# A change to a kernel

A Trainium2 kernel in raw Bass. Each change is traced through the code before it is run; then its result is given, and at the end why.

## The inputs

From the reference program:

~~~python
D_MODEL = 1024
BATCH = 1
SEQ = 1024
DEPTH = 1
DEC_BATCH = 8
DEC_SEQ = 4
PAST_LEN = 8192
PAGE_SIZE = 128
S5_WIDTH = D_MODEL // 4
S5_GROUP = 16
S5_GROUPS = S5_WIDTH // S5_GROUP
S5_STATE = 64
S5_DT_MIN = 1e-3
S5_DT_MAX = 1e-1
RW_WIDTH = D_MODEL // 2
RW_HEAD = 64
RW_HEADS = RW_WIDTH // RW_HEAD
RW_DECAY_LORA = 32
RW_AAA_LORA = 32
RW_GATE_LORA = 64
RW_COLS = 3 * RW_WIDTH + RW_DECAY_LORA + RW_AAA_LORA + RW_GATE_LORA
RW_SPLITS = (RW_WIDTH, 2 * RW_WIDTH, 3 * RW_WIDTH, 3 * RW_WIDTH + RW_DECAY_LORA,
             3 * RW_WIDTH + RW_DECAY_LORA + RW_AAA_LORA)
RW_GN_EPS = 1e-5 * RW_HEAD
HG_WIDTH = D_MODEL // 4
HG_HEAD = 64
HG_HEADS = HG_WIDTH // HG_HEAD
HG_CHUNK = 16
HG_GATE_FLOOR = 1e-30
N_BRANCH = 3
IN_COLS = S5_WIDTH + RW_COLS + 4 * HG_WIDTH + N_BRANCH * D_MODEL
D_FF = 256 * ((8 * D_MODEL // 3 + 255) // 256)
CONV_W = 3
RMS_EPS = 1e-6
F32 = jnp.float32
kernel_name = 'hybrid_s5_rwkv7_hgrn2_convffn_step'
~~~

The reference program's inputs, by name, type and shape:

~~~text
x_prompt: float32 [1, 1024, 1024]
x_sample: float32 [8, 4, 1024]
c_prompt: float32 [1, 1024]
c_sample: float32 [8, 1024]
state_s5: float32 [1, 8, 16, 64, 2]
state_rwkv_shift: float32 [1, 8, 1664]
state_rwkv: float32 [1, 8, 8, 64, 64]
state_hgrn: float32 [1, 8, 4, 64, 64]
state_ffn_conv: float32 [1, 8, 2, 5632]
w_ada: float32 [1, 1024, 6144]
b_ada: float32 [1, 6144]
g_mix: float32 [1, 1024]
g_ffn: float32 [1, 1024]
w_in: float32 [1, 1024, 6016]
s5_lambda_re: float32 [1, 16, 64]
s5_lambda_im: float32 [1, 16, 64]
s5_log_dt: float32 [1, 16]
s5_b_re: float32 [1, 16, 64, 16]
s5_b_im: float32 [1, 16, 64, 16]
s5_c_re: float32 [1, 16, 16, 64]
s5_c_im: float32 [1, 16, 16, 64]
s5_d: float32 [1, 256]
s5_w_glu: float32 [1, 256, 256]
s5_b_glu: float32 [1, 256]
rw_mu: float32 [1, 1664]
rw_w0: float32 [1, 512]
rw_w2: float32 [1, 32, 512]
rw_a0: float32 [1, 512]
rw_a2: float32 [1, 32, 512]
rw_g2: float32 [1, 64, 512]
rw_k_k: float32 [1, 512]
rw_k_a: float32 [1, 512]
rw_r_k: float32 [1, 8, 64]
rw_ln_w: float32 [1, 512]
rw_ln_b: float32 [1, 512]
hg_lb: float32 [1, 256]
hg_norm: float32 [1, 256]
w_lift_a: float32 [1, 256, 1024]
w_lift_b: float32 [1, 512, 1024]
w_lift_c: float32 [1, 256, 1024]
w_out: float32 [1, 1024, 1024]
w_up: float32 [1, 1024, 5632]
conv_w: float32 [1, 3, 5632]
conv_b: float32 [1, 5632]
w_down: float32 [1, 2816, 1024]
final_g: float32 [1024]
~~~

## The kernel

This version passes the check below. Parts that the changes do not touch are left out, as marked.

~~~python
import math
from contextlib import ExitStack
import concourse.bass as bass
from concourse import mybir
F32 = mybir.dt.float32
BF16 = mybir.dt.bfloat16
ALU = mybir.AluOpType
ACT = mybir.ActivationFunctionType
MUL, ADD, SUB, MAX = ALU.mult, ALU.add, ALU.subtract, ALU.max
P = 128
D = 1024
KT = D // P
# ... lines 13 to 15 left out
T = TP + TS
# ... lines 17 to 28 left out
RCH = 64
# ... lines 30 to 71 left out
def trunk(nc, I, O):
    ctx = ExitStack()
    def sb(name, shape, dt=F32):
        return ctx.enter_context(nc.sbuf_tensor(name, shape, dt))
    with ctx:
# ... lines 77 to 102 left out
        AR = 24220
        arena = sb("arena", [P, AR])
        def carve(off, *shape):
            n = math.prod(shape)
            assert off + n <= AR, (off, shape)
            a = arena[:, off:off + n]
# ... lines 109 to 112 left out
        ps = ctx.enter_context(nc.psum_tensor("ps", [P, 8, 512], F32))
        pb = [ps[:, i, :] for i in range(8)]
        sems = {}
        def sem(name):
            if name not in sems:
                sems[name] = ctx.enter_context(nc.semaphore(name))
            return sems[name]
# ... lines 120 to 181 left out
        X, XT = carve(16164, 16, RCH), carve(17188, 16, RCH)
        VB, Kt_ = carve(18212, 2, 2, 2, 4, RCH), carve(20260, 16, RCH)
        Yb, LT = carve(1065, 16, RCH), carve(3195, 16, RCH)
        LTm, Gm, Sb = carve(7332, 16, RCH), carve(8868, 16, RCH), carve(10404, 16, RCH)
        W0, U0, YT = Gm, Yb, LT
# ... lines 187 to 263 left out
        def odd_gate(i):
            return chunks[i][0] == "gate" and chunks[i][1] % 2 == 1
        def arrival(i):
            return "w_in2" if odd_gate(i) else f"w_in{i % 2}"
        def freed_by(i):
            k, c, _ = chunks[i]
            if k == "lora":
                return index[("gate", 2)]
            if k == "gate" and c < 2:
                return index[("hg", 0)]
            if k == "gate" and c != 4:
                return index[("gate", c - 2)]
            return i - 2
        loads = []
        total = {}
        for i, (k, c, _) in enumerate(chunks):
            total[arrival(i)] = total.get(arrival(i), 0) + 16 * len(wsrc(k, c))
            loads.append(total[arrival(i)])
        def wslot(i, off, n, cols):
            off += 2048 if odd_gate(i) else 0
            return W[:, i % 2, off:off + n * cols].rearrange("p (k c) -> p k c", k=n)
        def gcol(g):
            return slice(g * GW, (g + 1) * GW)
        def xrows(i):
            return P if i < 8 else TS
        def xsrc(i):
            return I["x_prompt"][0][P * i:P * (i + 1), :] if i < 8 else I["x_sample"].rearrange("n t d -> (n t) d")
        def xrow(i):
            return Y[0:P, i, 0:D] if i < 8 else xr[0:TS, 0, :]
        gst = Z[0][:, 0:T].rearrange("p (b t) -> p b t", b=3)
        gates = nc.dram_tensor("gates", [24, P, T], F32, kind="Internal").ap()
        xres = nc.dram_tensor("xres", [KT, P, T], F32, kind="Internal").ap()
        fine = fine.rearrange("p (r j t) -> p r j t", r=2, j=NJ)
        coarse = coarse.rearrange("p (r j t) -> p r j t", r=2, j=NJ)
        ctab, stab, mtab = (Y[:, 2:8, :].rearrange("p a b -> p (a b)")[:, NJ * M * i:NJ * M * (i + 1)] for i in range(3))
        res_t = sb("res_t", [P, TS])
        ldt = sb("ldt", [NJ, 2])
        pflag = sb("pflag", [P, 1])
        eps = sb("eps", [P, 1])
        flag = sb("flag", [P, 1])
        def level_at(j, l, s):
            return 10 * j + 2 * (l - 1) + s + 1
        def hg_group(n):
            return n // 6, n % 6
        def half_of(h):
# ... lines 309 to 314 stand in the diff
            return NC // 2 * (c % 2) + c // 2
        def pcol(c):
            return slice(RCH * pos(c), RCH * (pos(c) + 1))
        def lane(c):
            return 8 * (c // 8) + 4 * (c % 2) + c % 8 // 2
        def vb(c, kind):
            return VB[:, c // 8, c % 2, kind, c % 8 // 2, :]
        def col64(n):
            return slice(RCH * n, RCH * (n + 1))
        rs9 = hT[:, 0, 0:XQ]
        def in_two(x):
            return x.rearrange("p (g t) -> p g t", g=2)
        M11, M12, M21, M22 = (MG[:, 4 * a:4 * a + 4, HT * b:HT * (b + 1)] for a in range(2) for b in range(2))
        hflat = hT[:, :, :].rearrange("p a b -> p (a b)")
        MT2, MT3, MT1 = (four(hflat[:, 2112 * i:2112 * (i + 1)]) for i in range(3))
        MT4 = M12
        SM = [S124[0], [four(hflat[:, 6336 + 512 * i:6848 + 512 * i]) for i in range(3)]]
        part = [Yf[:, HT * i:HT * (i + 1)] for i in range(3)]
        def out_blocks(r):
            w = wslot(index[("out", r // 2)], 0, 8, 512)
            return [w[:, 4 * b:4 * b + 4, P * (2 * (r % 2) + a):P * (2 * (r % 2) + a + 1)]
                    for a in range(2) for b in range(2)]
        def out_product(r, x):
            return signals[index[("out", r // 2)]] + PRODUCTS * (r % 2) + x
        def blocks(r):
            w = wslot(index[("up", 2 * (r // 2))], 2048 * (r % 2), 8, 256)
            return [w[:, 4 * b:4 * b + 4, P * a:P * (a + 1)] for a in range(2) for b in range(2)]
        def product(r, x):
            return signals[index[("up", 2 * (r // 2))]] + PRODUCTS * (r % 2) + x
        def slots(r):
            return [2 * ((x - r) % 3) for x in range(3)]
        def corner(r, a, b):
            u = Uab[2 * (r % 2) + a]
            return in_two(u[:, 2 + HT * b:2 + HT * (b + 1)])
        def dec_of(u):
            return u[:, 2 + T:UL].rearrange("p (n t) -> p n t", t=LS + 2)
        def wide(b):
            return ps[:, b:b + 3, :].rearrange("p b t -> p (b t)")
        tiles = lambda x: x.rearrange("p (k c) -> p k c", c=HT)
        def down_in(half, a, b, k0, k1):
            K = down_k(half)
            return FFh[:, K * a + k0:K * a + k1, HT * b:HT * (b + 1)]
        def down_k(half):
            m0, m1 = HALVES[half]
            return (m1 - m0) // 2
# ... lines 360 to 399 left out
        def _(sp):
# ... lines 401 to 484 left out
            for u in range(3 * KT):
# ... lines 486 to 490 left out
                sp.dma_start(home, gates[KT * (u % 3) + u // 3]).then_inc(sem(f"sg_in{u % 3}"), 16)
# ... lines 492 to 538 left out
            def step(ins):
                done[0] += 1
                ins.then_inc(sem("pool_step"), 1)
                pool.wait_ge(sem("pool_step"), done[0])
# ... lines 543 to 671 left out
        def _(pe):
            readers = {}
            last_read = {}
            def take(*banks):
                for b in banks:
                    if b in last_read:
                        pe.wait_ge(sem(last_read[b][0]), last_read[b][1])
            def give(name, *banks):
                readers[name] = readers.get(name, 0) + 1
                for b in banks:
                    last_read[b] = (name, readers[name])
            def mm(out, lhsT, rhs, start=True, stop=True):
                return nc.tensor.matmul(out, lhsT, rhs, start=start, stop=stop, skip_group_check=True)
# ... lines 685 to 778 left out
            readers["xn_ready"] = KT - 1
# ... lines 780 to 920 left out
            def updates(t):
# ... lines 922 to 924 left out
                for c in range(NC):
                    for hh in range(2):
                        mm(wide(3)[half_of(hh), pcol(c)], Ktok[side(c, hh), pos(c), :], Vtok[side(c, hh), pos(c), :])
# ... lines 928 to 932 left out
            def outputs(t):
# ... lines 934 to 936 left out
                for c in range(NC):
                    for hh in range(2):
                        m = mm(wide(0)[half_of(hh), pcol(c)], Vtok[side(c, hh), pos(c), :], att[side(c, hh), pcol(c)],
# ... lines 940 to 1005 left out
            for j in range(4):
# ... lines 1007 to 1022 left out
                def gates(lo, hi):
                    for n in range(lo // KT, (hi - 1) // KT + 1):
                        gates_part(4 + 2 * j + n // 6, n % 6, max(lo - KT * n, 0), min(hi - KT * n, KT))
# ... lines 1026 to 1045 left out
                def both(bt):
                    for c in range(8 * bt, 8 * bt + 8):
                        for hh in range(2):
                            yield c, c % 2, c % 8 // 2, half_of(hh), side(c, hh)
                take(4, 5)
                for bt in range(2):
                    for c, par_, i, hp, sd in both(bt):
                        m = mm(pb[4 + par_][sd, col64(c // 2)], ARp[hp, c, 0, :], Bp[hp, c, :])
                m.then_inc(sem("la_done"), 1)
                give("la_ev", 4, 5)
                def with_a_r(src, bt, b):
                    take(b, b + 1)
                    for c, par_, i, hp, sd in both(bt):
                        m = mm(pb[b + par_][sd, P * i:P * (i + 1)], src[hp, c, :],
# ... lines 1060 to 1062 left out
                def values_b(bt):
                    take(0, 1)
                    for kind, src in ((0, Vp), (1, Bp)):
                        for c, par_, i, hp, sd in both(bt):
                            m = mm(pb[par_][sd, col64(4 * kind + i)], src[hp, c, :], idS[hp, :])
                    m.then_inc(sem("tk_done"), 1)
                    give("tk_ev", 0, 1)
                def x_turned(bt, b):
                    take(b, b + 1)
                    for c, par_, i, hp, sd in both(bt):
                        m = mm(pb[b + par_][hp, col64(i)], X[sd, pos(c), :], idS[sd, :])
                    m.then_inc(sem("tk_done"), 1)
                    give("tk_ev", b, b + 1)
                gates(0, 3)
                pe.wait_ge(sem("pads_ready"), 4 * j + 2)
                with_a_r(Bp, 0, 2)
                gates(3, 6)
                pe.wait_ge(sem("pads_ready"), 4 * j + 3)
                take(0, 1)
                for bt in range(2):
                    for c, par_, i, hp, sd in both(bt):
                        m = mm(pb[par_][sd, col64(c // 2)], Kp[hp, c, :], idS[hp, :])
                m.then_inc(sem("tk_done"), 1)
                give("tk_ev", 0, 1)
                gates(6, 8)
                with_a_r(Bp, 1, 4)
                gates(8, 11)
                pe.wait_ge(sem("la_ev"), 5 * j + 1)
                x_turned(0, 0)
                gates(11, 14)
                x_turned(1, 2)
                gates(14, 16)
                with_a_r(Kp, 0, 4)
                gates(16, 19)
                pe.wait_ge(sem("pads_ready"), 4 * j + 4)
                values_b(0)
                gates(19, 22)
                with_a_r(Kp, 1, 2)
                gates(22, 24)
                values_b(1)
                take(4, 5)
                for bt in range(2):
                    for c, par_, i, hp, sd in both(bt):
                        m = mm(pb[4 + bt][hp, col64(4 * par_ + i)], ARp[hp, c, 0, :], idS[hp, :])
                m.then_inc(sem("tk_done"), 1)
                give("tk_ev", 4, 5)
                def yy(l, s):
                    pe.wait_ge(sem("lt_ready"), level_at(j, l, s))
                    if l > 1:
                        pe.wait_ge(sem("zx_ev"), 8 * j + 2 * (l - 2) + s + 1)
                    take(2 * s, 2 * s + 1)
                    for c, par_, i, hp, sd in both(s):
                        m = mm(pb[2 * s + par_][hp, col64(i)], LT[sd, lane(c), :], X[sd, pos(c), :])
                    m.then_inc(sem("yy_done"), 1)
                    give("yy_ev", 2 * s, 2 * s + 1)
                def zt_ready(l, s):
                    pe.wait_ge(sem("yy_ev"), level_at(j, l, s))
                    if l == 1:
                        pe.wait_ge(sem("tk_ev"), 6 * j + 2 + s)
                    else:
                        pe.wait_ge(sem("zt_ev"), level_at(j, l - 1, s))
                def zx(l, s):
                    zt_ready(l, s)
                    take(2 * s, 2 * s + 1)
                    for c, par_, i, hp, sd in both(s):
                        m = mm(pb[2 * s + par_][sd, col64(4 + i)], XT[hp, lane(c), :], Yb[hp, lane(c), :])
                    m.then_inc(sem("zx_done"), 1)
                    give("zx_ev", 2 * s, 2 * s + 1)
                def xt_turned(l, s):
                    pe.wait_ge(sem("zx_ev"), 8 * j + 2 * (l - 1) + s + 1)
                    take(4, 5)
                    for c, par_, i, hp, sd in both(s):
                        m = mm(pb[4 + par_][hp, col64(4 * s + i)], X[sd, pos(c), :], idS[sd, :])
                    m.then_inc(sem("zt_done"), 1)
                    give("zt_ev", 4, 5)
                def zt(l, s):
                    zt_ready(l, s)
                    take(4 + s)
                    for c, par_, i, hp, sd in both(s):
                        m = mm(pb[4 + s][hp, col64(4 * par_ + i)], Yb[hp, lane(c), :], XT[hp, lane(c), :])
                    m.then_inc(sem("zt_done"), 1)
                    give("zt_ev", 4 + s)
                last = LEVELS - 1
                yy(1, 0)
                yy(1, 1)
                pe.wait_ge(sem("la_ev"), 5 * (j + 1))
                pe.wait_ge(sem("tk_ev"), 6 * j + 5)
                take(6, 7)
                for s in range(2):
# ... lines 1152 to 1157 stand in the diff
                        zx(l, s)
                        k = 3 * KT + 3 * (2 * (l - 1) + s)
                        gates(k, k + 3)
                        yy(l + 1, s)
                        xt_turned(l, s)
                gates(48, 52)
                zt(last, 0)
                zt(last, 1)
                pe.wait_ge(sem("cs_ready"), 2)
                ada_rows(8 + j, 7)
                pe.wait_ge(sem("tk_ev"), 6 * (j + 1))
                for s in range(2):
# ... lines 1170 to 1200 stand in the diff
                m.then_inc(sem("gm_done"), 1)
                readers["s_ready"] = 16 * j + 15
                give("s_ready", 4, 5)
                def quads(c):
                    for x in (c, c + 1):
                        for hh in range(2):
                            yield x, x % 2, half_of(hh), side(x, hh)
                def y_part(c):
                    for x, par_, hp, sd in quads(c):
                        mm(pb[2 + par_][hp, col64(x // 2)], vb(x, 0)[sd, :], KA[sd, lane(x), 1, :], c == 0, False)
                    for x, par_, hp, sd in quads(c):
                        m = mm(pb[2 + par_][hp, col64(x // 2)], U0[sd, pos(x), :], LA[sd, lane(x), 1, :], False, False)
                    return m
                def ar_part(s):
                    for c, par_, i, hp, sd in both(s):
                        m = mm(pb[par_][hp, col64(c // 2)], YT[sd, pos(c), :], LA[sd, lane(c), 1, :])
                    return m
                def y_carried(c):
                    return heads(lambda hp: mm(pb[2 + c % 2][hp, col64(c // 2)], Sb[hp, c - 1, :], ARp[hp, c, 1, :], False, True))
                gt1 = pb[1][:, 320:320 + P].rearrange("p (a t) -> p a t", a=2)
                take(2, 3)
                for c in range(0, 8, 2):
                    y_part(c)
                for c in range(1, 16):
                    par_, i = c % 2, c // 2
                    pe.wait_ge(sem("s_ready"), 16 * j + c)
                    if c == 1:
                        pe.wait_ge(sem("gm_ev"), j + 1)
                    heads(lambda hp: mm(pb[4 + par_][hp, col64(i)], Gm[hp, pos(c), :], Sb[hp, c - 1, :], False, True))\
                        .then_inc(sem("ds_done"), 1)
                    if c == 1:
                        y_part(8)
                        y_part(10)
                    elif c == 2:
                        y_part(12)
                        y_part(14).then_inc(sem("y_part"), 1)
                    elif c == 3:
                        take(0, 1)
                        ar_part(0)
                    elif c == 4:
                        ar_part(1).then_inc(sem("gm_done"), 1)
                        readers["ar_ready"] = 4 * j + 3
                        give("ar_ready", 0, 1)
# ... lines 1244 to 1250 stand in the diff
                            pe.wait_ge(sem("ar_ready"), 4 * (j + 1))
                        y_carried(2 * c - 17)
                        y_carried(2 * c - 16)
                    if c == 9:
                        take(0)
                        for x, src in enumerate((Vp, Bp, Kp)):
                            m = heads(lambda hp: mm(pb[0][hp, 64 * x:64 * x + 64], src[hp, 16, :], idS[hp, :]))
                        m.then_inc(sem("dec_done"), 1)
                        give("dec_copied", 0)
                    elif c == 10 or c == 11:
                        if c == 10:
                            take(1)
                        x, src = c - 10, (Bp, Kp)[c - 10]
                        heads(lambda hp: mm(pb[1][hp, P * x:P * (x + 1)], src[hp, 16, :],
                                            ARp[hp, 16, :, :].rearrange("p a b -> p (a b)")))
                        if c == 11:
                            heads(lambda hp: mm(pb[1][hp, 2 * P:2 * P + 64], ARp[hp, 16, 0, :], Bp[hp, 16, :]))\
                                .then_inc(sem("dec_done"), 1)
                            give("dec_made", 1)
                    elif c > 11:
                        for n in range(2 * c - 24, 2 * c - 22):
                            ts_ = slice(LS * n, LS * (n + 1))
                            m = heads(lambda hp: mm(gt1[hp, :, ts_], Sin[hp, n, :], ARp[hp, 16, :, ts_]))
                        if c == 15:
                            m.then_inc(sem("dec_done"), 1)
# ... lines 1276 to 1287 stand in the diff
                    mm(pb[0][hp, 0:64], GTs[hp, 0, :], idS[hp, :], True, False)
                    return mm(pb[0][hp, 0:64], dLK[hp, 1, 0, :], dT[hp, 0, :], False, True)
                heads(dg).then_inc(sem("dec_done"), 1)
                give("dec_copied", 0)
                pe.wait_ge(sem("dec_copied"), 3 * j + 2)
# ... lines 1293 to 1305 stand in the diff
                    mm(pb[5][hp, :], dT[hp, 1, :], Um[hp, :, :].rearrange("p a b -> p (a b)"), True, False)
                    return mm(pb[5][hp, :], dT[hp, 2, :], Vm[hp, :, :].rearrange("p a b -> p (a b)"), False, True)
                heads(dds).then_inc(sem("dds_done"), 1)
                give("dds_ev", 5)
                take(0)
                def dy(hp):
                    mm(pb[0][hp, 0:64], Ub[hp, :], dLK[hp, 0, 1, :], True, False)
# ... lines 1313 to 1319 stand in the diff
                    m = mm(pb[g][:, 0:GW], hones[:], Y[:, 2 + j, gcol(g)])
                m.then_inc(sem("sum_done"), 1)
                give("sum_ev", 0, 1, 2)
                gates(76, 84)
                pe.wait_ge(sem("ysq_ready"), j + 1)
                take(3, 4, 5)
                for g in range(G):
                    m = mm(pb[3 + g][:, 0:GW], hones[:], C2[:, gcol(g)])
                m.then_inc(sem("sum_done"), 1)
                give("sum_ev", 3, 4, 5)
                take(0, 1, 2)
                for g in range(G):
                    m = mm(pb[g][:, 0:GW], Lw[64:128, P * j:P * (j + 1)], Lx[64:128, gcol(g)])
                m.then_inc(sem("sum_done"), 1)
                give("sum_ev", 0, 1, 2)
                gates(84, 96)
                pe.wait_ge(sem("dds_ev"), j + 1)
                take(6)
                for n in range(NS):
                    m = heads(lambda hp: mm(pb[6][hp, 64 * n:64 * n + 64], Sout[hp, n, :], idS[hp, :]))
                m.then_inc(sem("so_done"), 1)
                give("rw_rows", 6)
                take(7)
                heads(lambda hp: mm(pb[7][hp, 0:64], Sb[hp, 15, :], idS[hp, :])).then_inc(sem("so_done"), 1)
                give("rw_rows", 7)
            def shift_rows(*parts):
                pe.wait_ge(sem("sho_ready"), RT)
                for b in parts:
                    take(6 + b % 2)
                    for q in range(4 if b < 3 else 1):
                        m = turn(pb[6 + b % 2][0:NSEQ, P * q:P * (q + 1)], shO[:, 4 * b + q, :])
                    m.then_inc(sem("sh_turned"), 1)
                    give("sh_rows", 6 + b % 2)
            for n in range(KT):
                i = index[("lift", n // 4)]
                if n % 4 == 0:
                    arrived(i)
                for br, (off, nk, y0) in enumerate(((0, 2, 0), (1024, 4, 2), (3072, 2, 6))):
                    b = 3 * ((3 * n + br + 1) % 2)
                    take(b, b + 1, b + 2)
                    w = wslot(i, off, nk, 512)
                    for g in range(G):
                        for k in range(nk):
                            m = mm(pb[b + g][:, 0:GW], w[:, k, P * (n % 4):P * (n % 4 + 1)], Y[:, y0 + k, gcol(g)],
                                   k == 0, k == nk - 1)
                    m.then_inc(sem("gemm_done"), 1)
# ... lines 1366 to 1415 left out
            readers["res_ev"] = 28
# ... lines 1417 to 1582 left out
        def _(act):
            done = [0]
            def step(ins):
                done[0] += 1
                ins.then_inc(sem("act_step"), 1)
                act.wait_ge(sem("act_step"), done[0])
            def copy(out, in_):
                return nc.scalar.activation(out, in_, ACT.Copy)
# ... lines 1591 to 1594 left out
            copy(cs32[:, :, 0:NSEQ], csT[:, :, :]).then_inc(sem("cs_ready"), 1)
# ... lines 1596 to 1601 left out
            def ada_copy(c, b):
# ... lines 1603 to 1606 left out
                copy(row, pb[b][:, :]).then_inc(sem("ada_ev"), 1)
# ... lines 1608 to 1636 left out
            nc.scalar.copy(V(1), V(0)).then_inc(sem("s5_fn"), 1)
# ... lines 1638 to 1676 left out
            for q, fn in enumerate((ACT.Silu, ACT.Sigmoid, ACT.Copy, ACT.Sigmoid)):
                if q == 2:
                    ring[0] += 2
                    for n in range(2 * NJ):
                        act.wait_ge(sem("e_done"), n + 1)
                        act.wait_ge(sem("ct_turned"), 4)
                        copy(SS[:, n % 2, n // 2, 1:M + 1], pb[6 + (n + 1) % 2][:, 0:M]).then_inc(sem("e_ev"), 1)
# ... lines 1684 to 1689 left out
            def save_gate(c, n, bank):
# ... lines 1691 to 1699 left out
                act.dma_start(gates[tile, :, gcol(g)], stage).then_inc(sem(f"gate_saved{u % 3}"), 16)
            def tokens(t, i, dst):
                act.wait_ge(sem("tok_done"), 2 * t + i + 1)
                copy(dst[:, :, :].rearrange("p c t -> p (c t)"), wide(0)[:, 0:TP + RCH]).then_inc(sem("tok_ev"), 1)
# ... lines 1704 to 1741 left out
            bank3 = lambda b: ps[:, b:b + 3, 0:GW]
            three = lambda x: x[:, 0:T].rearrange("p (g t) -> p g t", g=G)
            T1, T2, T3 = (z[:, 0:T] for z in Z[1:])
            for j in range(4):
# ... lines 1746 to 1751 left out
                rkv(1, 0, 1, 2)
                if j == 0:
                    act.wait_ge(sem("lora_mixed"), 2)
                    copy(cs32b[:, :, 0:NSEQ], csT[:, :, :]).then_inc(sem("cs_ready"), 1)
                act.wait_ge(sem("sum_done"), 7 * j + 1)
                nc.scalar.activation(three(WS), bank3(0), ACT.Sigmoid, bias=par("rw_w0", j)).then_inc(sem("lora_ev"), 1)
                act.wait_ge(sem("mixed"), 5 * j + 2)
                nc.scalar.activation(Y[:, 2 + j, :], KK, ACT.Square).then_inc(sem("ksq_ready"), 1)
                rkv(0, 0)
                act.wait_ge(sem("sum_done"), 7 * j + 2)
                nc.scalar.activation(three(AS), bank3(0), ACT.Sigmoid, bias=par("rw_a0", j)).then_inc(sem("lora_ev"), 1)
                act.wait_ge(sem("mixed"), 5 * j + 3)
                nc.scalar.activation(C2, CW, ACT.Exp, scale=-C_DECAY).then_inc(sem("decays"), 1)
                act.wait_ge(sem("decays"), 3 * j + 1)
                nc.scalar.activation(CW, CW, ACT.Exp, scale=C_DECAY).then_inc(sem("decays"), 1)
                nc.scalar.activation(WS, WS, ACT.Exp, scale=-C_DECAY).then_inc(sem("decays"), 1)
                rkv(0, 1)
                root(Y[:, 2 + j, :], 4 + 2 * j, 2.0 ** 30, False)
                rkv(0, 2)
                act.wait_ge(sem("sin_done"), j + 1)
                copy(Sin[:].rearrange("p a b -> p (a b)"), pb[6][:, :]).then_inc(sem("sin_ev"), 1)
                copy(X[:, :, :], idS[:, :].unsqueeze(1).to_broadcast([P, 16, RCH])).then_inc(sem("x_unit"), 1)
                rkv(2, 0, 1, 2)
                eight = lambda x, s: x[:, 8 * s:8 * s + 8, :].rearrange("p (a c) t -> p a (c t)", a=2)
                pairs = lambda b: ps[:, b:b + 2, :].rearrange("p b t -> p (b t)")
                def turned_out(n, dst, src):
                    act.wait_ge(sem("tk_done"), 6 * j + n)
                    copy(dst, src).then_inc(sem("tk_ev"), 1)
                turned_out(1, Kt_[:].rearrange("p c t -> p (c t)"), pairs(0))
                save(0)
                turned_out(2, eight(XT, 0), ps[:, 0:2, 0:256])
                turned_out(3, eight(XT, 1), ps[:, 2:4, 0:256])
                save(1)
                turned_out(4, VB[:, 0].rearrange("p a b c t -> p (a b c t)"), pairs(0))
                save(2)
                turned_out(5, VB[:, 1].rearrange("p a b c t -> p (a b c t)"), pairs(0))
                turned_out(6, LTm[:].rearrange("p c t -> p (c t)"), pairs(4))
                for l in range(1, LEVELS):
                    for s in range(2):
                        act.wait_ge(sem("yy_done"), level_at(j, l, s))
                        copy(eight(Yb, s), ps[:, 2 * s:2 * s + 2, 0:256]).then_inc(sem("yy_ev"), 1)
                    if l == 1:
                        act.wait_ge(sem("wy_done"), 3 * j + 1)
                        copy(W0[:].rearrange("p c t -> p (c t)"), ps[:, 6:8, :].rearrange("p b t -> p (b t)"))\
                            .then_inc(sem("wy_ev"), 1)
                    if l > 2:
# ... lines 1798 to 1805 stand in the diff
                copy(dT[:].rearrange("p a b -> p (a b)"), pb[0][:, 0:192]).then_inc(sem("dec_copied"), 1)
                act.wait_ge(sem("dec_done"), 7 * j + 4)
                copy(dYb, pb[5][:, 0:64]).then_inc(sem("dec_copied"), 1)
                act.wait_ge(sem("dec_done"), 7 * j + 5)
                copy(dLTm, pb[0][:, 0:64]).then_inc(sem("dec_copied"), 1)
                save(7)
                save(8)
                act.wait_ge(sem("centred"), j + 1)
                nc.scalar.activation(C2, C1, ACT.Square).then_inc(sem("ysq_ready"), 1)
                save(9)
                root(Kc, 5 + 2 * j)
                save(10)
                save(11)
                act.wait_ge(sem("rw_done"), j + 1)
                act.wait_ge(sem("so_done"), 2 * (j + 1))
                copy(SO[:, 0:8, :].rearrange("p a b -> p (a b)"), pb[6][:, :]).then_inc(sem("rw_rows"), 1)
                copy(SO[:, 8, :], pb[7][:, 0:64]).then_inc(sem("rw_rows"), 1)
            for b in range(4):
                act.wait_ge(sem("sh_turned"), b + 1)
                n = 512 if b < 3 else P
                copy(shrow2[0:NSEQ, 512 * b:512 * b + n], pb[6 + b % 2][0:NSEQ, 0:n]).then_inc(sem("sh_rows"), 1)
            for k in range(3):
                act.wait_ge(sem(f"gate_saved{k}"), 16 * 24)
            for r in range(4):
                x, y, z = slots(r)
                act.wait_ge(sem("gemm_done"), out_product(r, 1))
                if r:
                    act.wait_ge(sem("res_ev"), 7 * r)
                copy(in_two(part[0]), ps[:, x:x + 2, 0:HG]).then_inc(sem("p12_ev"), 1)
            nc.scalar.preload_act_table_set("natural_log_exp_and_others")
            halves = (slice(0, HT), slice(HT, T))
            def square(dst, k, half):
                nc.scalar.activation(dst[:, halves[half]], xT[:, k, halves[half]], ACT.Square).then_inc(sem("ysq_ready"), 1)
            def half_root(half):
                act.wait_ge(sem("sq_done"), 2 + half)
                b = 4 + 2 * half
                step(nc.scalar.activation(in_two(rstd2[:, halves[half]]), ps[:, b:b + 2, 0:HG], ACT.Ln,
                                          scale=1.0 / D, bias=eps[:]))
                nc.scalar.activation(rstd2[:, halves[half]], rstd2[:, halves[half]], ACT.Exp, scale=-0.5)\
                    .then_inc(sem("rs_ready"), 1)
            act.wait_ge(sem("acc_ready"), 2)
            square(rstd2, KT - 1, 0)
            act.wait_ge(sem("acc_ready"), 3)
            square(rstd2, KT - 1, 1)
            half_root(0)
# ... lines 1851 to 1854 left out
            for a, cols in enumerate((slice(0, HT), slice(HT, TP))):
                for k in range(KT):
                    if a and k == 4:
                        x, y, z = slots(0)
                        act.wait_ge(sem("gemm_done"), product(0, 1))
                        copy(corner(0, 0, 1), ps[:, x:x + 2, 0:HG]).then_inc(sem("p12_ev"), 1)
# ... lines 1861 to 1863 left out
            def rows_out(n):
# ... lines 1865 to 1867 left out
                copy(cvr[0:18, n % 2, :], pb[7][0:18, :]).then_inc(sem("conv_rows"), 1)
            def decode_rows(r):
# ... lines 1870 to 1872 left out
                for a in range(2):
                    u = Uab[2 * s + a]
                    src = 2 * s + a
                    copy(dec_of(u)[:, :, 0:2], pb[6][:, 16 * src:16 * src + 16].rearrange("p (n r) -> p n r", r=2))
                    copy(dec_of(u)[:, :, 2:], u[:, 2 + TP:2 + T].rearrange("p (n t) -> p n t", t=LS))\
                        .then_inc(sem("u_in"), 1)
                act.wait_ge(sem("u_in"), 2 * (r + 1))
            def state_rows(r):
# ... lines 1881 to 1883 left out
                for a in range(2):
                    u = Uab[2 * s + a]
                    src = 2 * s + a
                    copy(cob[:, src, 0:2], u[:, TP:TP + 2])
                    copy(cob[:, src, 2:18].rearrange("p (n r) -> p n r", r=2), dec_of(u)[:, :, 4:6])\
# ... lines 1889 to 1895 left out
            for half, (m0, m1) in enumerate(HALVES):
                for r in range(m0, m1):
# ... lines 1898 to 1901 left out
                    if r:
# ... lines 1903 to 1905 left out
                        copy(corner(r, 0, 1), ps[:, x:x + 2, 0:HG]).then_inc(sem("p12_ev"), 1)
# ... lines 1907 to 1911 left out
                    copy(corner(r, 0, 0), ps[:, x:x + 2, 0:HG]).then_inc(sem("p12_ev"), 1)
# ... lines 1913 to 1916 left out
                for c in range(4):
# ... lines 1918 to 1920 left out
                    copy(in_two(down_part(half)[0]), ps[:, x:x + 2, 0:HG]).then_inc(sem("p12_ev"), 1)
# ... lines 1922 to 1938 left out
        def _(dve):
            counts = {}
            v = nc.vector
            def step(ins, name="dve_step"):
                counts[name] = counts.get(name, 0) + 1
                ins.then_inc(sem(name), 1)
                dve.wait_ge(sem(name), counts[name])
            bank3 = lambda b: ps[:, b:b + 3, 0:GW]
# ... lines 1947 to 1979 left out
            for k in range(KT):
                step(tt(in_two(hT[:, k, 0:TP]), in_two(xT[:, k, 0:TP]), ps[:, 2:4, :], MUL), "xn_ready")
# ... lines 1982 to 2236 left out
            def carried(t):
# ... lines 2238 to 2243 left out
                step(v.tensor_copy(Sc[:, 0, :], u[:, pos(0)]))
                for c in range(1, NC):
                    step(stt(Sc[:, c, :], Sc[:, c - 1, :], E6[:, c:c + 1], u[:, pos(c)], MUL, ADD),
# ... lines 2247 to 2311 left out
            for j in range(4):
# ... lines 2313 to 2334 left out
                step(v.tensor_copy(PC[:, 16:16 + NS], chunked(C2)[1][:, :, LS - 1]))
                dve.wait_ge(sem("rs_ready"), 4 + 2 * j)
                step(stt(KK, KK, 2.0 ** 15, Y[:, 2 + j, :], MUL, MUL))
                for o, a, b in zip(pads(pc(0)), chunked(KK), chunked(WS)):
                    step(stt(o, a, -1.0, b, MUL, MUL))
                step(tt(AS, KK, AS, MUL))
                for o, a, b in zip(pads(Bp), chunked(AS), chunked(CW)):
                    step(tt(o, a, b, MUL))
                for _ in range(3):
                    step(v.memset(flag[:], 0.0), "pads_ready")
                step(stt(Rc, Rc, par("rw_r_k", j), Kc, MUL, MUL), "rk_ready")
                dve.wait_ge(sem("sum_done"), 7 * j + 4)
                step(v.tensor_copy(three(T2), bank3(0)), "sum_ev")
                dve.wait_ge(sem("x_unit"), j + 1)
                dve.wait_ge(sem("la_done"), 5 * j + 1)
                step(v.copy_predicated(X[:, :, :], m_l0[:].bitcast(words).unsqueeze(1).to_broadcast([P, 16, RCH]),
                                       ps[:, 4:6, :].rearrange("p b (c t) -> p (b c) t", t=RCH)), "la_ev")
                def masked(x, dst, bt, b):
                    dve.wait_ge(sem("la_done"), 5 * j + x)
                    step(tt(dst[:, 8 * bt:8 * bt + 8].rearrange("p c a t -> p c (a t)"),
                            ps[:, b:b + 2, :].rearrange("p b (c t) -> p (b c) t", t=P),
                            m_ar[:].rearrange("p a t -> p (a t)").unsqueeze(1).to_broadcast([P, 8, P]), MUL), "la_ev")
                masked(2, LA, 0, 2)
                masked(3, LA, 1, 4)
                dve.wait_ge(sem("z_ev"), z_at(3))
                dve.wait_ge(sem("sin_ev"), j + 1)
                mix(Z[3], 8 + j, Z[1][:, 0:T], pads(Vp), "mixed")
                step(v.memset(flag[:], 0.0), "pads_ready")
                masked(4, KA, 0, 4)
                masked(5, KA, 1, 2)
                for a, b in zip(chunked(T2), pads(Vp)):
                    step(tt(a, a, b, MUL))
                last = LEVELS - 1
                for l in range(1, LEVELS):
                    for s in range(2):
                        if l < last:
                            dve.wait_ge(sem("zx_done"), 8 * j + 2 * (l - 1) + s + 1)
                            x = X[:].rearrange("p (a s c) t -> p s a (c t)", a=2, s=2)[:, s]
                            step(tt(x, ps[:, 2 * s:2 * s + 2, 256:512], x, ADD), "zx_ev")
                        dve.wait_ge(sem("zt_done"), level_at(j, l, s))
                        xt = XT[:, 8 * s:8 * s + 8, :]
                        if l < last:
                            step(v.tensor_copy(xt.rearrange("p (a c) t -> p a (c t)", a=2),
                                               ps[:, 4:6, 256 * s:256 * s + 256]), "zt_ev")
                        else:
# ... lines 2380 to 2386 stand in the diff
                def carry(c):
                    step(v.tensor_scalar(Sb[:, c, :], pb[4 + c % 2][:, col64(c // 2)], PC[:, c:c + 1], None, MUL), "s_ready")
                dve.wait_ge(sem("gm_done"), 3 * j + 2)
                carry(0)
                for c in range(1, 16):
                    dve.wait_ge(sem("ds_done"), 15 * j + c)
                    carry(c)
                    if 5 <= c < 9:
                        par_, u = c % 2, (c - 5) // 2
                        if c == 5:
                            dve.wait_ge(sem("gm_done"), 3 * j + 3)
                        r = ARp[:, 8 * u + par_:8 * u + 8:2, 1, :]
                        step(tt(r, pb[par_][:, 256 * u:256 * u + 256].rearrange("p (c t) -> p c t", t=RCH), r, ADD), "ar_ready")
                dve.wait_ge(sem("dec_done"), 7 * j + 3)
                lk = pb[1][:, 0:256].rearrange("p (x a t) -> p x a t", x=2, a=2)
                step(tt(dLK[:], lk, m_ard[:].unsqueeze(1).to_broadcast([P, 2, 2, RCH]), MUL))
                step(tt(dX, pb[1][:, 256:320], m_l0[:], MUL))
                step(tt(dX, dX, idS[:], ADD))
                step(tt(dXT, dLK[:, 0, 0, :], m_lt[:, 0, :], MUL))
                step(tt(dXT, dXT, idS[:], ADD))
                step(tt(dLT, dLK[:, 0, 0, :], m_lt[:, 1, :], MUL), "dec_made")
                step(v.tensor_copy(GTs[:, :, 0:TS], pb[1][:, 320:320 + P].rearrange("p (a t) -> p a t", a=2)[:, :, 0:TS]), "dec_made")
                dve.wait_ge(sem("ry_done"), 2 * j + 1)
                y = Y[:, 2 + j, :]
                for par_ in range(2):
                    step(v.tensor_copy(y[:, 0:TP].rearrange("p (c a t) -> p a c t", a=2, t=RCH)[:, par_],
                                       pb[2 + par_].rearrange("p (c t) -> p c t", t=RCH)), "ry_ev" if par_ else "dve_step")
                seqs = m4[:, :].unsqueeze(2).to_broadcast([P, NS, RCH])
                over = lambda x: x.unsqueeze(1).to_broadcast([P, NS, RCH])
                dve.wait_ge(sem("dec_copied"), 3 * j + 1)
                step(tt(Vm[:], over(dT[:, 0, :]), seqs, MUL))
                dve.wait_ge(sem("dec_done"), 7 * j + 6)
                step(tt(dXT, pb[1][:, 0:64], dXT, ADD), "dec_made")
                dve.wait_ge(sem("dec_done"), 7 * j + 7)
                step(v.tensor_copy(Ub, pb[4][:, 0:64]))
                step(tt(Um[:], over(Ub), seqs, MUL))
                step(v.memset(flag[:], 0.0), "dec_made")
                dve.wait_ge(sem("dds_done"), j + 1)
                f8 = lambda x: x.rearrange("p c t -> p (c t)")
                step(tt(f8(Sout[:]), pb[5], f8(Sin[:]), ADD))
                step(tt(Sout[:], Sout[:], PC[:, 16:16 + NS].unsqueeze(2).to_broadcast([P, 8, RCH]), MUL), "dds_ev")
                dve.wait_ge(sem("ry_done"), 2 * (j + 1))
                y = Y[:, 2 + j, :]
                step(tt(y[:, TP:T], pb[0][:, 0:TS], GTs[:, 1, 0:TS], ADD), "ry_ev")
                dve.wait_ge(sem("sum_done"), 7 * j + 5)
# ... lines 2432 to 2505 left out
            def combined(r, x, out, a, b, op):
                dve.wait_ge(sem("gemm_done"), product(r, x))
                step(tt(out, a, ps[:, b:b + 2, 0:HG], op), "comb")
# ... lines 2509 to 2517 left out
            for r in range(4):
                x, y, z = (ps[:, b:b + 2, 0:HG] for b in slots(r))
# ... lines 2520 to 2563 left out
            def down_pair(half, c):
                K, m1 = down_k(half), HALVES[half][1]
                x, y, z = (ps[:, b:b + 2, 0:HG] for b in slots(m1 + c))
# ... lines 2567 to 2662 left out
    I = dict(zip(_INS, args[:len(_INS)]))
# ... lines 2664 to 2693 left out
~~~

## The check

Each version is built for the chip and then run in the instruction-level simulator with its race detector on. The run must end, and the outputs must be finite and agree with the reference within bounds. A version can fail by a data race, a semaphore race, a deadlock, NaN or inf, wrong values, a read of memory that it has not written, or a refusal by the build. The simulator fills memory that was never written with NaN and refuses most reads of bytes that still belong to an earlier tile.

## Change 1, to the kernel above

~~~diff
--- before.py
+++ after.py
@@ -309,6 +309,14 @@
             return slice(64 * h, 64 * h + 64)
         def low_half(h):
             return slice(64 * h, 64 * h + TS)
+        def yu_bank(c):
+            return 2 * (c % 2) + c // 8
+        def lw_pair(c, hp):
+            gap = 8868 + RCH * pos(c) - (7332 + RCH * lane(c))
+            a = 7332 + RCH * lane(c)
+            return arena[hp, a:a + 2 * gap].rearrange("p (x t) -> p x t", x=2)[:, :, 0:RCH]
+        def yu(b, x):
+            return ps[:, b:b + 2, :].rearrange("p b t -> p (b t)").rearrange("p (u x t) -> p u x t", x=2, t=RCH)[:, :, x, :]
         def side(c, h):
             return half_of(h if c % 2 == 0 else 1 - h)
         def pos(c):
@@ -1152,6 +1160,7 @@
                     for c, par_, i, hp, sd in both(s):
                         m = mm(pb[6 + par_][hp, col64(c // 2)], KA[sd, lane(c), 0, :], vb(c, 0)[sd, :])
                 m.then_inc(sem("wy_done"), 1)
+                readers["wy_ev"] = 3 * j
                 give("wy_ev", 6, 7)
                 for l in range(1, last):
                     for s in range(2):
@@ -1170,31 +1179,30 @@
                     pe.wait_ge(sem("zt_ev"), level_at(j, last, s))
                     if s == 0:
                         take(0, 1)
+                    if s == 0:
+                        take(2, 3)
+                        pe.wait_ge(sem("wy_ev"), 3 * j + 1)
                     for c, par_, i, hp, sd in both(s):
-                        m = mm(pb[par_][sd, col64(c // 2)], XT[hp, lane(c), :], LTm[hp, lane(c), :])
-                    if s:
-                        m.then_inc(sem("wy_done"), 1)
-                        give("wy_ev", 0, 1)
-                    else:
-                        take(2, 3)
-                        pe.wait_ge(sem("wy_ev"), 2 * j + 1)
-                    for c, par_, i, hp, sd in both(s):
-                        m = mm(pb[2 + par_][sd, col64(c // 2)], XT[hp, lane(c), :], W0[hp, pos(c), :])
-                m.then_inc(sem("wy_done"), 1)
+                        m = mm(pb[yu_bank(c)][sd, P * i:P * (i + 1)], XT[hp, lane(c), :], lw_pair(c, hp))
+                m.then_inc(sem("wy_done"), 2)
+                readers["wy_ev"] = 3 * j + 2
+                give("wy_ev", 0, 1)
+                readers["u0_ev"] = 2 * j + 1
                 give("u0_ev", 2, 3)
                 take(4, 5)
                 for s in range(2):
                     for c, par_, i, hp, sd in both(s):
                         mm(pb[4 + par_][hp, col64(c // 2)], Kt_[sd, pos(c), :], vb(c, 0)[sd, :], c < 2, False)
-                pe.wait_ge(sem("wy_ev"), 2 * (j + 1))
+                pe.wait_ge(sem("wy_ev"), 3 * (j + 1))
+                pe.wait_ge(sem("u0_ev"), 2 * j + 1)
                 take(0, 1)
-                gates(52, 54)
+                gates(52, 56)
                 for s in range(2):
                     for c, par_, i, hp, sd in both(s):
                         m = mm(pb[par_][hp, col64(c // 2)], YT[sd, pos(c), :], vb(c, 1)[sd, :])
                 m.then_inc(sem("gm_done"), 1)
                 give("gm_ev", 0, 1)
-                pe.wait_ge(sem("u0_ev"), j + 1)
+                pe.wait_ge(sem("u0_ev"), 2 * (j + 1))
                 for s in range(2):
                     for c, par_, i, hp, sd in both(s):
                         m = mm(pb[4 + par_][hp, col64(c // 2)], vb(c, 1)[sd, :], U0[sd, pos(c), :], False, False)
@@ -1244,7 +1252,7 @@
                     elif c == 5:
                         ada_cols(8 + j, 7)
                     elif c < 9:
-                        gates(48 + c, 49 + c if c < 8 else 58)
+                        gates(50 + c, 51 + c if c < 8 else 60)
                     else:
                         if c == 9:
                             pe.wait_ge(sem("y_part"), j + 1)
@@ -1276,12 +1284,12 @@
                             give("dec_made", 1)
                 y_carried(15).then_inc(sem("ry_done"), 1)
                 give("ry_ev", 2, 3)
-                gates(58, 60)
+                gates(60, 62)
                 pe.wait_ge(sem("dec_made"), 4 * j + 1)
                 take(5)
                 heads(lambda hp: mm(pb[5][hp, 0:64], dLT[hp, :], dX[hp, :])).then_inc(sem("dec_done"), 1)
                 give("dec_copied", 5)
-                gates(60, 62)
+                gates(62, 64)
                 pe.wait_ge(sem("dec_made"), 4 * j + 2)
                 take(0)
                 def dg(hp):
@@ -1293,13 +1301,13 @@
                 take(1)
                 heads(lambda hp: mm(pb[1][hp, 0:64], dYb[hp, :], dXT[hp, :])).then_inc(sem("dec_done"), 1)
                 give("dec_made", 1)
-                gates(62, 64)
+                gates(64, 66)
                 pe.wait_ge(sem("dec_made"), 4 * j + 3)
                 pe.wait_ge(sem("dec_copied"), 3 * j + 3)
                 take(4)
                 heads(lambda hp: mm(pb[4][hp, 0:64], dXT[hp, :], dLTm[hp, :])).then_inc(sem("dec_done"), 1)
                 give("dec_made", 4)
-                gates(64, 66)
+                gates(66, 68)
                 pe.wait_ge(sem("dec_made"), 4 * j + 4)
                 take(5)
                 def dds(hp):
@@ -1313,7 +1321,7 @@
                     return mm(pb[0][hp, 0:64], dT[hp, 0, :], dLK[hp, 1, 1, :], False, True)
                 heads(dy).then_inc(sem("ry_done"), 1)
                 give("ry_ev", 0)
-                gates(66, 76)
+                gates(68, 76)
                 pe.wait_ge(sem("ry_ev"), 2 * (j + 1))
                 take(0, 1, 2)
                 for g in range(G):
@@ -1798,8 +1806,8 @@
                         save(l)
                 ada_copy(8 + j, 7)
                 act.wait_ge(sem("wy_done"), 3 * j + 2)
-                copy(YT[:].rearrange("p c t -> p (c t)"), ps[:, 0:2, :].rearrange("p b t -> p (b t)"))\
-                    .then_inc(sem("wy_ev"), 1)
+                copy(YT[:, 0:8, :], yu(0, 0)).then_inc(sem("wy_ev"), 1)
+                copy(U0[:, 0:8, :], yu(0, 1)).then_inc(sem("wy_ev"), 1)
                 ada_mod(8 + j, 7)
                 save(6)
                 act.wait_ge(sem("dec_done"), 7 * j + 1)
@@ -2380,7 +2388,8 @@
                             xt = xt.rearrange("p c t -> p (c t)")
                             step(tt(xt, pb[4 + s], xt, ADD), "zt_ev")
                 dve.wait_ge(sem("wy_done"), 3 * (j + 1))
-                step(v.tensor_copy(U0[:].rearrange("p c t -> p (c t)"), ps[:, 2:4, :].rearrange("p b t -> p (b t)")), "u0_ev")
+                step(v.tensor_copy(YT[:, 8:16, :], yu(2, 0)), "u0_ev")
+                step(v.tensor_copy(U0[:, 8:16, :], yu(2, 1)), "u0_ev")
                 dve.wait_ge(sem("gm_done"), 3 * j + 1)
                 step(tt(Gm[:], ps[:, 0:2, :].rearrange("p b (c t) -> p (b c) t", t=RCH),
                         idS[:, :].unsqueeze(1).to_broadcast([P, 16, RCH]), ADD), "gm_ev")
~~~

### Trace

1. Hunks in order.
- Helpers `yu_bank`, `lw_pair`, `yu`: index maps over banks 0 to 3 and over the arena at 7332 (`LTm`) and 8868 (`W0`).
- PE: `readers["wy_ev"] = 3 * j` before the banks 6,7 give.
- PE: two 64-column products per chunk become one 128-column product in banks 0 to 3. `wy_done` rises by 2 once, the waits become `wy_ev` 3j+1 and 3(j+1), and `u0_ev` 2j+1 and 2(j+1).
- PE: gate ranges shift by two from 52 to 68.
- ACT: copies `YT[0:8]` and `U0[0:8]` from banks 0,1, one `wy_ev` each.
- DVE: copies `YT[8:16]` and `U0[8:16]` from banks 2,3, one `u0_ev` each.

2. Does `lw_pair` reach the right blocks? pos(c) = 8(c%2)+c//2 with NC = 16, and lane(c) = 8(c//8)+4(c%2)+c%8//2. At c=0 both are 0, so gap is 1536: blocks at 7332 and 8868. At c=1 pos is 8 and lane is 4, so gap is 1792: start 7588, second block 9380 = 8868+64*8. At c=8 pos is 4 and lane is 8, so gap is 1280: start 7844, second 9124 = 8868+64*4. At c=15 both are 15: 8292 and 9828. The farthest end is 8292+3072 = 11364, under 24220, and the kept columns are 0:RCH of each half. The gap is always positive, so the operand is `LTm[lane]` beside `W0[pos]`, as the two old products read.

3. Are those bytes written first? `LTm` comes from `turned_out(6, LTm...)`, and PE waits `tk_ev` at 6(j+1) before the loop. `W0` comes from ACT's copy on the first `wy_ev` of the round; PE waits `wy_ev` at 3j+1, and ACT gives three per round, so that copy is 3j+1. For j=0 it is 1, for j=3 it is 10. Both are ordered.

4. Is the output layout consistent with the readers? Bank 2(c%2)+c//8, columns P*i with i = c%8//2. c=0,2,4,6 fill bank 0, c=8..14 fill bank 1, odd chunks fill 2 and 3. `yu(0, x)` flattens 1024 columns into 8 units of two 64-column halves; unit = 4(c//8)+i = c//2, which is pos(c) for even c. `yu(2, x)` gives c//2 for odd c, and pos is 8+c//2, so the DVE slice 8:16 fits. Half 0 is the `LTm` product (`YT`), half 1 the `W0` product (`U0`). Both copies are [128, 8, 64] on each side; 4*128 fp32 columns fill exactly one 2 KiB bank.

5. Could two row tiles write one bank and quadrant? The Trainium skill's PSUM page makes that a collision. Even c has sd equal to hp, odd c has them swapped. Since c%2 selects the bank pair, banks 0,1 see only unswapped products and banks 2,3 only swapped ones. Each bank half therefore takes a single row tile. Every product starts its own group and nothing accumulates across, so a cleared written-bit harms none.

6. Is the new moving operand accepted? It is [64, 2, 64] with a step of 1280 to 1792 elements, while the output is [64, 128]. The count is equal at 128. Printed products elsewhere flatten, as in `ARp[hp, 16, :, :].rearrange("p a b -> p (a b)")`, but there the blocks could merge; `gt1[hp, :, ts_]` uses a strided three-dimensional moving operand with a like-shaped output. Whether the builder compares shapes or only sizes is not shown, and the Trainium skill does not say. Start partitions 0 and 64 are legal and step fits 16 bits. This stays a residual risk.

7. `m.then_inc(sem("wy_done"), 2)`: can a matmul add 2? The skill's overview says compute semaphores increment by 1, and the printed compute increments are all 1; three memsets even raise `pads_ready` one at a time. It is unclear from the printed code whether this is a builder check. On values alone: the first product makes 3j+1, this one 3j+3. ACT's wait at 3j+2 and DVE's at 3j+3 are both met only by this last product. Matmuls complete in program order, so all four banks have landed. A second residual risk, not a proven fault.

8. `wy_ev` counts. ACT per round: `W0` 3j+1, `YT` 3j+2, `U0` 3j+3. PE's first give after `readers = 3j` records 3j+1 for banks 6,7; the second after 3j+2 records 3j+3 for banks 0,1. At j=1: 4 and 6. DVE gives `u0_ev` 2j+1 and 2j+2; the give after `readers = 2j+1` records 2j+2 for banks 2,3. Each semaphore has one incrementing engine among the printed lines.

9. Are the consumers gated for both halves? The gm product reads all of `YT`: ACT's half by `wy_ev` 3(j+1), DVE's by `u0_ev` 2j+1. The `U0` products wait `u0_ev` 2(j+1), with ACT's half already covered by 3j+3. `y_part` and `ar_part` come later on PE. Banks 2,3 are retaken through `take(2, 3)` at 2j+2, and gm rewrites 0,1 after 3j+3. ACT reads 0,1 while DVE reads 2,3, so no bank is shared.

10. Write hazards on the shared storage: `YT` is `LT`, `U0` is `Yb`. The last PE readers, `yy` and `zt(last)`, precede the products on PE, so `wy_done` orders both copying engines after them. ACT's `Yb` writes reach DVE through `yy_ev`, PE and `wy_done`. `Gm` overwrites `W0` after `gm_done` 3j+1, later than every `lw_pair` read. Pool's lines are left out, so any wait of its own on these names cannot be checked.

11. Gates: 52-56, then c=6 gives 56-57, c=7 57-58, c=8 58-60, then 60-62, 62-64, 64-66, 66-68, 68-76. Contiguous with no repeat. Does any wait turn circular? Tile 6 now ends before gm and tile 7 starts at c=6, still after `ada_cols` at c=5. ACT's `save(6)` follows `ada_mod` and precedes its `dec_done` waits, so tile 8 at 64 can find its bank freed even if it is the one of tile 6. Tile 9 begins at 72, after all decode products, as before. `gates_part` is left out, but tile order is unchanged. No cycle appears.

12. Does taking banks 2,3 ahead of the s=0 products add a cycle? `take(2, 3)` waits for `yy_ev` of the last level, already required by `zt_ready`. No.

13. Weighing: maps, counts, waits and row tiles all close. Remaining doubts are the increment of 2 and the unequal operand rank, both build questions that no printed line settles. The riskiest new access is PE's read of DVE's `YT[8:16]`, closed by `pe.wait_ge(sem("u0_ev"), 2 * j + 1)`. The forecast is a pass, with a build refusal as the main alternative.

Verdict before the run: it passes the check (chance of passing: 77 in 100).

### Result

The version passed the check. It also gave the right result on a Trainium2 chip.

## Why change 1 passed

A near version failed with a data race:

~~~text
PsumBankConflict: PSUM bank conflict (core 0): Activation READ(ps) and the earlier DVE READ(ps) both use PSUM bank 0, partitions 0-31, and nothing orders them: the earlier instruction is DVE instruction #490 and engine Activation is only synchronized with DVE instructions through #489.
Prior Instruction I-15127 : DVE TensorCopy wait:S[wy_done]>=3 out=[dt.float32@arena_set+1065:[[24220, 128], [1, 1024]]] in=[dt.float32@ps_set+64:[[4096, 128], [128, 16], [1, 64]]]  update:S[u0_ev]++1
[cut]
~~~

From that version to this one (the hunks that bear on the fault; 3 others are left out):

~~~diff
--- before.py
+++ after.py
@@ -316,6 +316,6 @@
             a = 7332 + RCH * lane(c)
             return arena[hp, a:a + 2 * gap].rearrange("p (x t) -> p x t", x=2)[:, :, 0:RCH]
-        def yu(x):
-            return ps[:, 0:4, :].rearrange("p b t -> p (b t)").rearrange("p (u x t) -> p u x t", x=2, t=RCH)[:, :, x, :]
+        def yu(b, x):
+            return ps[:, b:b + 2, :].rearrange("p b t -> p (b t)").rearrange("p (u x t) -> p u x t", x=2, t=RCH)[:, :, x, :]
         def side(c, h):
             return half_of(h if c % 2 == 0 else 1 - h)
@@ -1803,6 +1807,6 @@
                 ada_copy(8 + j, 7)
                 act.wait_ge(sem("wy_done"), 3 * j + 2)
-                copy(YT[:], yu(0))\
-                    .then_inc(sem("wy_ev"), 1)
+                copy(YT[:, 0:8, :], yu(0, 0)).then_inc(sem("wy_ev"), 1)
+                copy(U0[:, 0:8, :], yu(0, 1)).then_inc(sem("wy_ev"), 1)
                 ada_mod(8 + j, 7)
                 save(6)
@@ -2385,5 +2389,6 @@
                             step(tt(xt, pb[4 + s], xt, ADD), "zt_ev")
                 dve.wait_ge(sem("wy_done"), 3 * (j + 1))
-                step(v.tensor_copy(U0[:], yu(1)), "u0_ev")
+                step(v.tensor_copy(YT[:, 8:16, :], yu(2, 0)), "u0_ev")
+                step(v.tensor_copy(U0[:, 8:16, :], yu(2, 1)), "u0_ev")
                 dve.wait_ge(sem("gm_done"), 3 * j + 1)
                 step(tt(Gm[:], ps[:, 0:2, :].rearrange("p b (c t) -> p (b c) t", t=RCH),
~~~

The fused product leaves both results in all four banks. Each 128-column block of `pb[yu_bank(c)][sd, P * i:P * (i + 1)]` holds a `YT` half and a `U0` half. A single `then_inc(sem("wy_done"), 2)` then releases ACT (3j+2) and DVE (3j+3) together, with nothing between the two engines.

The near version split the work by result. ACT ran `copy(YT[:], yu(0))` and DVE `v.tensor_copy(U0[:], yu(1))`, each over banks 0 to 3. The message prints the DVE copy: `ps_set+64`, 16 blocks of 64 columns, `wy_done>=3`, written to arena 1065, which is `Yb`/`U0` in round 0. Its Activation partner is cut, but is likely the `YT` copy. The conflict is two reads of bank 0, partitions 0-31.

The rule is in the message and on the Trainium skill's PSUM page: two engines may not touch one bank and quadrant at once, reads against reads included.

The passing version splits by bank. ACT takes `yu(0, 0)` and `yu(0, 1)`, in banks 0,1; DVE takes `yu(2, 0)` and `yu(2, 1)`, in banks 2,3. In the kernel before the change, the two results lay in separate bank pairs, so one copy per result never met the other.

The trace in hindsight. Step 9 decided it: "ACT reads 0,1 while DVE reads 2,3, so no bank is shared". Step 4 supports it with the bank map. Step 13 ranked PE's read of `YT[8:16]` as riskiest, whereas the near run failed on the bank split that step 9 had closed. The result settles step 6's doubt over the three-dimensional moving operand and step 7's over the increment of 2: both were built, passed the simulator and gave the right result on the chip. Steps 10 and 11 rested partly on left-out lines, Pool's and `gates_part`, and both named them.

To carry over. When products are fused so that two results share PSUM banks and one increment releases two evacuating engines, check that the copies are divided by bank (or ordered by a wait) and not by result, since even two reads of one bank and quadrant conflict.
